# A change to a kernel

A Trainium2 kernel in raw Bass. Each change is traced through the code before it is run; then its result is given, and at the end why.

## The inputs

From the reference program:

~~~python
D_MODEL = 1024
BATCH = 1
SEQ = 256
DEPTH = 2
GRID_W = 64
CTX_LEN = 256
HEAD_DIM = 64
A_HEADS = (D_MODEL // HEAD_DIM) // 2
A_KV_HEADS = 2
A_WIDTH = A_HEADS * HEAD_DIM
B_HEADS = (D_MODEL // HEAD_DIM) // 2
B_WIDTH = B_HEADS * HEAD_DIM
DECAY_LORA = 64
ICLR_LORA = 64
GATE_LORA = 128
C_HEADS = D_MODEL // HEAD_DIM
C_KV_HEADS = 4
C_WIDTH = C_HEADS * HEAD_DIM
WINDOW = 128
Q_BLOCK = 128
D_FF = 2816
N_MOD = 9
ROPE_THETA = 10000.0
EPS = 1e-6
GN_EPS = 64e-5
NEG_BIG = -1e30
A_COLS = A_WIDTH + 2 * A_KV_HEADS * HEAD_DIM
A_SPLITS = (A_WIDTH, A_WIDTH + A_KV_HEADS * HEAD_DIM)
RWKV_COLS = 3 * B_WIDTH + 2 * DECAY_LORA + 2 * ICLR_LORA + GATE_LORA
RWKV_SPLITS = (B_WIDTH, 2 * B_WIDTH, 3 * B_WIDTH, 3 * B_WIDTH + 2 * DECAY_LORA,
               3 * B_WIDTH + 2 * DECAY_LORA + 2 * ICLR_LORA)
EVEN_COLS = A_COLS + RWKV_COLS
ODD_COLS = C_WIDTH + 2 * C_KV_HEADS * HEAD_DIM
ODD_SPLITS = (C_WIDTH, C_WIDTH + C_KV_HEADS * HEAD_DIM)
ATTN_QBLOCK = 128
def setup_inputs(seed=0):
    out = dict(first_inputs(seed))
    for name, value in second_inputs(seed + 1).items():
        if name != "x":
            out[name + "_2"] = value
    return out
def setup_inputs(seed=0):
    import zlib
    import numpy as np
    out = dict(_drawn_inputs(seed))
    spreads = {}
    factors = {'q_gain': 8.0,
     'k_gain': 8.0,
     'rwkv_w2': 4.206,
     'rwkv_k_k': 6.811,
     'rwkv_k_a': 4.948,
     'rwkv_gn_w': 8.0,
     'rwkv_gn_b': 8.0,
     'sink': 8.0,
     'l0_norm_2': 5.519,
     'l0_b_mod_2': 3.897,
     'l0_mla_q_norm_2': 8.0,
     'l0_mla_w_uq_2': 4.408,
     'l0_mla_kv_norm_2': 8.0,
     'l0_mlstm_conv_b_2': 64.0,
     'l0_mlstm_b_i_2': 63.922,
     'l0_mlstm_norm_2': 6.803,
     'l1_norm_2': 3.949,
     'l1_b_mod_2': 4.035,
     'l1_gla_norm_2': 8.0,
     'l1_na_rpb_2': 8.0}
    for name, (base, spread) in spreads.items():
        noise = np.random.default_rng([zlib.crc32(name.encode()), seed]).standard_normal(out[name].shape)
        drawn = base * np.exp(spread * noise) if base else spread * noise
        out[name] = __import__('jax').numpy.asarray(drawn.astype(out[name].dtype))
    for name, factor in factors.items():
        out[name] = (out[name] * factor).astype(out[name].dtype)
    return out
~~~

## The kernel

This version passes the check below. Parts that the changes do not touch are left out, as marked.

~~~python
from contextlib import ExitStack
import numpy as np
import concourse.bass as bass
from concourse import mybir
F32 = mybir.dt.float32
F32R = mybir.dt.float32r
BF16 = mybir.dt.bfloat16
ALU = mybir.AluOpType
ACT = mybir.ActivationFunctionType
AX = mybir.AxisListType
P = 128
D = 1024
# ... lines 13 to 17 left out
FT = DFF // P
# ... lines 19 to 23 left out
RING = 4
# ... lines 25 to 50 left out
def ffn_slabs(f):
    return [(f"ffn_in{f}", 4 * FT), (f"ffn_out{f}", len(OUT_PARTS) * KT)]
SLABS = [("mods", MOD_BATCHES[0][1]), *ffn_slabs(0), ("even_in", 21), ("even_out", KT), *ffn_slabs(1), *ffn_slabs(2),
         ("odd_in", 12), ("odd_out", KT), *ffn_slabs(3), ("l0_in", 30), ("mla_up", 6), ("l0_out", KT), ("l1_in", 29),
         ("l1_out", KT)]
SLAB_AT, N_SLABS = offsets(SLABS)
SPLIT_AT, _ = offsets([(stage, 2 * FT if stage.startswith("ffn_in") else n) for stage, n in SLABS
                              if not stage.startswith(("mods", "mla_up"))])
FIRST_SPLITS = [stage for stage in SPLIT_AT if not stage.startswith("ffn_out")]
VECTOR_SPLIT_AT, _ = offsets([(stage, n - 2 if stage in FIRST_SPLITS else n) for stage, (_, n) in SPLIT_AT.items()])
# ... lines 61 to 81 left out
    return sum(len(attention_units(which)) for which in ATTENTIONS[:a])
def build(nc, xin, ctx2, stream_k, stream_f, vecs, consts, tables, small, nabias, out):
    VO, NV = offsets(VECS)
    CO, NCST = offsets(CONSTS)
    TO, _ = offsets(TABLES)
    SO, NS = offsets(SMALL)
    with ExitStack() as ctx:
# ... lines 89 to 103 left out
        ring = sb("weight_ring", [P, RING, D])
# ... lines 105 to 119 left out
        def C(name, i=0, n=None):
            o, w = CO[name]
            return cst[:, o + i:o + i + (w if n is None else n)]
        def TAB(name, i=0, n=None):
# ... lines 124 to 126 left out
            return SPARE[:, :, :].rearrange("p a t -> p (a t)")[:, o + i:o + i + (w if n is None else n)]
# ... lines 128 to 144 left out
        slot_full = [sem(f"slot_full{i}") for i in range(RING)]
        slab_done = sem("slab_multiplied")
# ... lines 147 to 150 left out
        split_ready = sem("weights_lo_ready")
# ... lines 152 to 179 left out
        def take(pe, n, i=None, per=0):
            full = 16 * (n // RING + 1)
            pe.wait_ge(slot_full[n % RING], full if i is None else i * (16 * per // RING) + full)
            return ring[:, n % RING, :]
        def split_hi(act, place, n, words=D, i=None, per=0):
            w = take(act, n, i, per)
            act.activation(SPLIT[:, place % 2, 0, 0:words], w[:, 0:words], ACT.Copy).then_inc(hi_ready, 1)
        def split_lo(eng, place, n, count, words=D, ready=split_ready):
            eng.wait_ge(hi_ready, count)
            eng.tensor_tensor(SPLIT[:, place % 2, 1, 0:words], ring[:, n % RING, 0:words],
                              SPLIT[:, place % 2, 0, 0:words].bitcast(F32), ALU.subtract).then_inc(ready, 1)
        def first_slab(stage, k):
            return SLAB_AT[stage][0] + (2 * k if stage.startswith("ffn") else k)
        def first_splits_scalar(act, stage):
            names = list(SPLIT_AT)
            if stage != names[0]:
                last = names[names.index(stage) - 1]
                act.wait_ge(slab_done, sum(SLAB_AT[last]))
            for k in range(2):
                split_hi(act, k, first_slab(stage, k))
        def first_splits_gpsimd(pool, stage):
            for k in range(2):
                split_lo(pool, k, first_slab(stage, k), SPLIT_AT[stage][0] + k + 1, D, first_ready)
# ... lines 203 to 229 left out
        def halves_of(n):
            return [(h, ring[:, n % RING, h * T:(h + 1) * T]) for h in range(2)]
        def counted(i, c, step):
            return c if i is None else i * step + c
        def mod_firsts(act, n, before, i=None, per=0, buf=MODW2[0]):
            take(act, n, i, per)
            if before is not None:
                act.wait_ge(slab_done, counted(i, before + 1, per))
            for h, w in halves_of(n):
                act.activation(buf[:, h, 0, :], w, ACT.Copy).then_inc(mod_first, 1)
        def mod_seconds(act, n, q, i=None, buf=MODW2[0]):
            for h, w in halves_of(n):
                act.wait_ge(mod_rest, counted(i, 2 * q + h + 1, 8))
                act.activation(buf[:, h, 1, :], w, ACT.Copy).then_inc(mod_second, 1)
        def mod_split_scalar(act, n, q, before, i=None, per=0, buf=MODW2[0]):
            mod_firsts(act, n, before, i, per, buf)
            mod_seconds(act, n, q, i, buf)
        def mod_split_vector(dve, n, q, i=None, buf=MODW2[0]):
            for h, w in halves_of(n):
                dve.wait_ge(mod_first, counted(i, 2 * q + h + 1, 8))
                dve.tensor_tensor(w, w, buf[:, h, 0, :], ALU.subtract).then_inc(mod_rest, 1)
            for h, w in halves_of(n):
                dve.wait_ge(mod_second, counted(i, 2 * q + h + 1, 8))
                dve.tensor_tensor(buf[:, h, 2, :], w, buf[:, h, 1, :], ALU.subtract).then_inc(mod_third, 1)
        def mod_product(pe, q, cond, column, i=None, buf=MODW2[0]):
            out = pb[7][:, column:column + 6] if i is None else pb[7][:, bass.ds(i * 24 + column, 6)]
            for kt in range(KT):
                h = kt // (KT // 2)
                if kt % (KT // 2) == 0:
                    pe.wait_ge(mod_third, counted(i, 2 * q + h + 1, 8))
# ... lines 260 to 263 left out
            mm.then_inc(slab_done, 1)
        FIRST_MODS = MOD_BATCHES[0][1]
        def mods_scalar(act):
            for n in range(RING):
                mod_split_scalar(act, n, n, n - 2 if n >= 2 else None, buf=MODW2[n % 2])
            with act.Fori(0, FIRST_MODS // RING - 1) as i:
                for n in range(RING, 2 * RING):
                    mod_split_scalar(act, n, n, n - 2, i, RING, MODW2[n % 2])
# ... lines 272 to 280 left out
        def mods_tensor(pe):
            pe.wait_ge(parts_ready, 1)
            for n in range(RING):
                mod_product(pe, n, 0, 6 * n, buf=MODW2[n % 2])
            with pe.Fori(0, FIRST_MODS // RING - 1) as i:
                for n in range(RING, 2 * RING):
                    mod_product(pe, n, 0, 6 * n, i, MODW2[n % 2])
        def first_mods_vector(dve):
            for n in range(RING):
                mod_split_vector(dve, n, n, buf=MODW2[n % 2])
            with dve.Fori(0, FIRST_MODS // RING - 1) as i:
                for n in range(RING, 2 * RING):
                    mod_split_vector(dve, n, n, i, MODW2[n % 2])
        def mods_vector(dve, b, done):
            lo, hi = MOD_BATCHES[b]
            dve.wait_ge(slab_done, done)
# ... lines 297 to 302 left out
            for q in range(lo // KT, hi // KT):
                group = MODS[:, q * KT:(q + 1) * KT, :]
                if q in MOD_SCALES:
                    dve.tensor_scalar(group, group, 1.0, None, ALU.add)
                    if MOD_SCALES[q] is not None:
# ... lines 308 to 313 left out
        def square_tiles(act, cols, x_ready, x0):
            a, b = cols
            for kt in range(KT):
                if x_ready is not None:
# ... lines 318 to 394 left out
        def linear_tensor(pe, p):
            stage, n, norm = LINEARS[p]
            def product(m, i, run, cols):
                a, b = cols
                c = VECTOR_SPLIT_AT[stage][0] + run + m + 1
                pe.wait_ge(split_ready, c if i is None else i * 4 + c)
                c = linear_copies_before(p, m % 2) - 2 + (run + m) // 2 + 1
                pe.wait_ge(copied[m % 2], c if i is None else i * 2 + c)
# ... lines 403 to 407 left out
                mm.then_inc(slab_done, 1)
# ... lines 409 to 417 left out
        def linear_steps(eng, p, step):
            n, run = LINEARS[p][1], 0
            for r, (turns, cols) in enumerate(LINEAR_RUNS[p]):
                last = r == len(LINEAR_RUNS[p]) - 1
                if turns > last:
                    with eng.Fori(0, turns - last) as i:
# ... lines 424 to 428 left out
        def linear_out(m, i, a, b):
            return BIG[:, m, a:b] if i is None else BIG[:, bass.ds(i * 4 + m, 1), a:b].rearrange("p o t -> p (o t)")
        def linear_scalar(act, p):
            stage, n, _ = LINEARS[p]
            n0 = SLAB_AT[stage][0]
            def step(m, i, cols):
                a, b = cols
                act.wait_ge(slab_done, n0 + m + 1 if i is None else i * 4 + (n0 + m + 1))
                if i is not None or m + 2 < n:
# ... lines 438 to 441 left out
        def linear_vector(dve, p):
            stage, n, _ = LINEARS[p]
            n0, s0 = SLAB_AT[stage][0], SPLIT_AT[stage][0]
            def step(m, i, cols):
                a, b = cols
                if i is not None or m + 2 < n:
                    split_lo(dve, m, n0 + m + 2, s0 + m + 3 if i is None else i * 4 + (s0 + m + 3))
                if m % 2:
                    dve.wait_ge(slab_done, n0 + m + 1 if i is None else i * 4 + (n0 + m + 1))
                    dve.tensor_copy(linear_out(m, i, a, b), pb[m % 4][:, a:b]).then_inc(copied[1], 1)
            linear_steps(dve, p, step)
        def all_copied(eng, p, who):
            eng.wait_ge(copied[who], linear_copies_before(p + 1, who))
# ... lines 455 to 460 left out
        def residual_tensor(pe, r):
            stage, (a, b), _ = RESIDUALS[r]
            s0 = VECTOR_SPLIT_AT[stage][0]
            pe.wait_ge(first_ready, 2 * FIRST_SPLITS.index(stage) + 2)
            with pe.Fori(0, KT // 4) as i:
                for k in range(4):
                    pe.wait_ge(split_ready, i * 4 + (s0 + k + 1))
# ... lines 468 to 473 left out
                    mm.then_inc(slab_done, 1)
        def residual_scalar(act, r):
# ... lines 476 to 481 left out
            for m in range(2, KT):
                act.wait_ge(slab_done, n0 + m - 1)
                split_hi(act, m, n0 + m)
        def residual_vector(dve, r):
            stage, cols, gate = RESIDUALS[r]
            a, b = cols
            n0, s0 = SLAB_AT[stage][0], SPLIT_AT[stage][0]
# ... lines 489 to 492 left out
            for m in range(KT):
                if m + 2 < KT:
                    split_lo(dve, m, n0 + m + 2, s0 + m + 3)
                dve.wait_ge(slab_done, n0 + m + 1)
                add_tile(dve, cols, X[:, m, :], MODS[:, gate + m, :], pb[m % 4], mixer_added)
        HIDDEN, GATE = WORK[:, 17:19, :], WORK[:, 19, :]
        PER = 8
        def mods_before(f):
            return FIRST_MODS + 2 * FT * f
        def ffn_loop(eng, f, turn):
            n0, turns = SLAB_AT[f"ffn_in{f}"][0], FT // 2 - 1
            with eng.Fori(0, turns) as i:
                turn(i, n0, 0)
            turn(None, n0 + PER * turns, 2 * turns)
        def ffn_tensor(pe, f):
            a, b = FFNS[f][0]
            stage = f"ffn_in{f}"
            norm, s0 = (0, 2, 3, 5)[f], VECTOR_SPLIT_AT[stage][0]
            pe.wait_ge(mods_ready, f + 1)
            pe.wait_ge(first_ready, 2 * FIRST_SPLITS.index(stage) + 2)
            t = 0
            for turns, cond in FFN_RUNS[f]:
                t0, q0 = f * FT + t, mods_before(f) + 2 * t
                with pe.Fori(0, turns) as i:
                    for k in range(4):
                        pe.wait_ge(split_ready, i * 4 + (s0 + 2 * t + k + 1))
                        pe.wait_ge(hidden if k % 2 else gated, i * 2 + (t0 + k // 2 + 1))
                        for kt in range(KT):
                            if k == 0:
                                pe.wait_ge(input_split, norm * KT + kt + 1)
                            mm = split_product(pe, pb[k][:, a:b], k, kt, H_HI[:, kt, a:b], H_LO[:, kt, a:b], kt == 0,
                                               kt == KT - 1)
                        mm.then_inc(slab_done, 1)
                        mod_product(pe, q0 + k, cond, 6 * (2 * t + k), i)
                t += 2 * turns
            s0 = VECTOR_SPLIT_AT[f"ffn_out{f}"][0]
            pe.wait_ge(mods_ready, f + 2)
            with pe.Fori(0, KT // 4) as i:
                for k in range(4):
                    pe.wait_ge(ffn_added, i * 4 + (f * KT + k + 1))
                    t = 0
                    for part, n in enumerate(OUT_PARTS):
                        s = len(OUT_PARTS) * k + part
                        pe.wait_ge(split_ready, i * 4 * len(OUT_PARTS) + (s0 + s + 3))
                        for q in range(n):
                            if k == 0:
                                pe.wait_ge(hidden_split, f * FT + t + 1)
                            mm = split_product(pe, pb[4 + k][:, a:b], s, q, HID[:, t, a:b], HID[:, FT + t, a:b], t == 0,
                                               t == FT - 1)
                            t += 1
                        mm.then_inc(slab_done, 1)
        def out_slabs(f):
            n0 = SLAB_AT[f"ffn_out{f}"][0]
            return [(n0 + s, OUT_PARTS[s % len(OUT_PARTS)] * P) for s in range(len(OUT_PARTS) * KT)]
        def hidden_tile(t, i, a, b):
            return HID[:, t, a:b] if i is None else HID[:, bass.ds(i * 2 + t, 1), a:b].rearrange("p o t -> p (o t)")
        def ffn_scalar(act, f):
            a, b = FFNS[f][0]
            slabs = out_slabs(f)
            def turn(i, n, t):
                act.activation(warm[:, :], epsb[:, 0:1], ACT.Silu)
                for k in range(4):
                    j, with_mod = k // 2, i is not None or k < 3
                    q = mods_before(f) + 2 * t + k + 1
                    act.wait_ge(slab_done, counted(i, n + 2 * k + 1, PER))
                    if i is None and k >= 2:
                        split_hi(act, k, *slabs[k - 2])
                    else:
                        split_hi(act, k, n + 2 * k + 4, D, i, PER)
                    if with_mod:
                        mod_firsts(act, n + 2 * k + 3, n + 2 * k + 1, i, PER)
                    if k % 2:
                        act.wait_ge(hidden, counted(i, 2 + f * FT + t + j + 1, 2))
                        act.activation(hidden_tile(t + j, i, a, b), HIDDEN[:, j, a:b], ACT.Copy).then_inc(hidden_hi, 1)
                    if with_mod:
                        mod_seconds(act, n + 2 * k + 3, q, i)
                    if k % 2 == 0:
                        act.wait_ge(hidden, counted(i, 1 + f * FT + t + j + 1, 2))
                        act.activation(GATE[:, a:b], pb[2 * j][:, a:b], ACT.Silu).then_inc(gated, 1)
            n0 = SLAB_AT[f"ffn_in{f}"][0]
            act.wait_ge(input_split, ((0, 2, 3, 5)[f] + 1) * KT)
            mod_split_scalar(act, n0 + 1, mods_before(f), n0 - 1)
            ffn_loop(act, f, turn)
# ... lines 576 to 584 stand in the diff
                    if k % 2:
                        dve.drain()
# ... lines 587 to 596 stand in the diff
                        dve.wait_ge(hidden_hi, counted(i, f * FT + t + j + 1, 2))
                        dve.tensor_tensor(hidden_tile(FT + t + j, i, a, b), HIDDEN[:, j, a:b],
                                          hidden_tile(t + j, i, a, b).bitcast(F32), ALU.subtract).then_inc(hidden_split, 1)
            mod_split_vector(dve, SLAB_AT[f"ffn_in{f}"][0] + 1, mods_before(f))
            ffn_loop(dve, f, turn)
            mods_vector(dve, f + 1, SLAB_AT[f"ffn_out{f}"][0])
            for s in range(2, len(slabs) + 2):
                if s < len(slabs):
                    split_lo(dve, s, slabs[s][0], s1 + s + 1, slabs[s][1])
                if (s - 1) % len(OUT_PARTS) == 0:
                    kt = (s - 1) // len(OUT_PARTS) - 1
                    dve.wait_ge(slab_done, slabs[s - 2][0] + 1)
                    for q, p, r in segments((a, b)):
                        ins = dve.scalar_tensor_tensor(out=X[:, kt, p:r], in0=pb[4 + kt % 4][:, p:r],
                                                       scalar=MODS[:, gate + kt, q:q + 1], in1=X[:, kt, p:r],
                                                       op0=ALU.mult, op1=ALU.add)
                    ins.then_inc(ffn_added, 1)
        def attention_operands(which, t, b, qt):
            q0, nk = qt * P, (TC if qt < 2 else T)
            rows = slice(HD * b, HD * b + HD)
            if which == "even":
                pairs = [(BIG[rows, t, q0:q0 + P], BIG[rows, 4, 0:nk])]
                return pairs, nk, H[rows, t, q0:q0 + P], HD * b
            if which == "odd":
                pairs = [(BIG[rows, t, q0:q0 + P], BIG[rows, 8 + t // 4, 0:nk])]
                return pairs, nk, H[rows, t, q0:q0 + P], t // 4 * P + HD * b
            if which == "mla":
                rope = slice(64 * (1 - b), 64 * (1 - b) + 32)
                pairs = [(WORK[rows, 2 * t + b, q0:q0 + P], WORK[rows, 8 + t, 0:nk]),
                         (WORK[rope, 2 * t + b, q0:q0 + P], BIG[rope, 29, 0:nk])]
                return pairs, nk, H[rows, t, q0:q0 + P], t * P + HD * b
            pairs = [(BIG[rows, 8 + t, q0:q0 + P], BIG[rows, 12 + t, 0:nk])]
            return pairs, nk, H[rows, 4 + t, q0:q0 + P], t * P + HD * b
        score_bank = (pb[0], pb[1], pb[6])
        PROBS = WORK[:, 24:27, :]
        def attend_tensor(pe, a):
            which, u0 = ATTENTIONS[a], units_before(a)
            units = attention_units(which)
            n = len(units)
            pe.wait_ge(heads_ready, a + 1)
            pe.wait_ge(values_ready, a + 1)
            for it in range(n + 3):
                if it < n:
                    pairs, nk, _, _ = attention_operands(which, *units[it])
                    if it >= 3:
                        pe.wait_ge(probs_ready, u0 + it - 2)
                    for i, (q, k) in enumerate(pairs):
                        mm = pe.matmul(score_bank[it % 3][:, 0:nk], q, k, start=i == 0, stop=i == len(pairs) - 1)
                    mm.then_inc(scores_ready, 1)
                u = it - 2
                if 0 <= u < n:
                    nk = attention_operands(which, *units[u])[1]
                    pe.wait_ge(probs_scaled, u0 + u + 1)
                    if u >= 2:
                        pe.wait_ge(turned_copied, u0 + u - 1)
                    for i in range(nk // P):
                        mm = pe.transpose(pb[2 + u % 2][:, i * P:(i + 1) * P], PROBS[:, u % 3, i * P:(i + 1) * P],
                                          C("ident"))
                    mm.then_inc(probs_turned, 1)
                u = it - 3
                if 0 <= u < n:
                    _, nk, _, ch = attention_operands(which, *units[u])
                    b = units[u][1]
                    pe.wait_ge(turned_copied, u0 + u + 1)
                    if u >= 2:
                        pe.wait_ge(mixed_copied, u0 + u - 1)
                    for i in range(nk // P):
                        mm = pe.matmul(pb[4 + u % 2][HD * b:HD * b + HD, 0:P], WORK[:, 12 + i, ch:ch + HD],
                                       WORK[:, 22 + u % 2, i * P:(i + 1) * P], start=i == 0, stop=i == nk // P - 1)
                    mm.then_inc(mixed, 1)
        def attend_vector(dve, a):
            which, u0 = ATTENTIONS[a], units_before(a)
            units = attention_units(which)
            n = len(units)
            if which == "odd":
                dve.wait_ge(tables_loaded, 16 * 2)
            if which == "na":
                dve.wait_ge(tables_loaded, 16 * 4)
                dve.wait_ge(nab_loaded, 16)
            for it in range(n + 4):
                if it < n:
                    t, b, qt = units[it]
                    nk = attention_operands(which, t, b, qt)[1]
                    sc, st = score_bank[it % 3], stat[:, it % 3, :]
                    dve.wait_ge(scores_ready, u0 + it + 1)
                    if which in ("odd", "na"):
                        mask = TAB("wmask" if which == "odd" else "namask", (qt - 2) * TC, TC)
                        dve.tensor_tensor(sc[:, TC:T], sc[:, TC:T], mask, ALU.add)
                        dve.drain()
# ... lines 686 to 826 left out
        def mla_heads_scalar(act):
# ... lines 828 to 836 left out
            for h in range(8):
                act.wait_ge(slab_done, UP0 + h // 2 + 1)
                act.activation(WORK[:, h, :], pb[h][:, :], ACT.Copy, scale=96 ** -0.5).then_inc(q_copied, 1)
            act.wait_ge(slab_done, UP0 + 5)
# ... lines 841 to 846 left out
        def mla_heads_tensor(pe):
# ... lines 848 to 856 left out
            for n in range(4):
                w = take(pe, UP0 + n)
# ... lines 859 to 864 left out
                mm.then_inc(slab_done, 1)
            for n in range(2):
                w = take(pe, UP0 + 4 + n)
# ... lines 868 to 872 left out
                mm.then_inc(slab_done, 1)
# ... lines 874 to 879 left out
        def mla_heads_vector(dve):
# ... lines 881 to 887 left out
            dve.wait_ge(slab_done, UP0 + 6)
# ... lines 889 to 1114 left out
        def wkv_scalar(act):
# ... lines 1116 to 1120 left out
            def decays(g):
                AL_, _, KA_ = FACTORS[g % 2]
# ... lines 1123 to 1479 left out
        def readout_scalar(act, k):
            h0, o0, z0, (a, b), _ = READOUTS[k]
            if o0 is not None:
# ... lines 1483 to 1499 left out
        def readout_vector(dve, k):
# ... lines 1501 to 1503 left out
            if o0 is not None:
# ... lines 1505 to 1771 left out
            mlstm_vector(dve)
            readout_vector(dve, 0)
            residual_vector(dve, 2)
            norm_vector(dve, 7)
            linear_vector(dve, 3)
            attend_vector(dve, 3)
            gla_vector(dve)
            readout_vector(dve, 1)
            residual_vector(dve, 3)
            gain_norm_vector(dve, 1)
        @block.scalar
        def _(act):
            setup_scalar(act)
            mods_scalar(act)
            inputs_scalar(act)
            norm_scalar(act, 0, "ffn_in0")
            ffn_scalar(act, 0)
            norm_scalar(act, 1, "even_in", ffn_added, 4 + 1)
            linear_scalar(act, 0)
            even_heads_scalar(act)
            attend_scalar(act, 0)
            wkv_features_scalar(act)
            wkv_scalar(act)
            wkv_readout_scalar(act)
            residual_scalar(act, 0)
            norm_scalar(act, 2, "ffn_in1", mixer_added, 4 + 1)
            ffn_scalar(act, 1)
            norm_scalar(act, 3, "ffn_in2", ffn_added, 4 + KT + 1)
            ffn_scalar(act, 2)
            norm_scalar(act, 4, "odd_in", ffn_added, 4 + 2 * KT + 1)
            linear_scalar(act, 1)
            odd_heads_scalar(act)
            attend_scalar(act, 1)
            residual_scalar(act, 1)
            norm_scalar(act, 5, "ffn_in3", mixer_added, 4 + KT + 1)
            ffn_scalar(act, 3)
            gain_norm_scalar(act, 0, ffn_added, 4 + 3 * KT + 1)
            act.wait_ge(ctx2_loaded, 16)
            norm_scalar(act, 6, "l0_in", scaled, GAIN_NORMS[0][2] * KT + 1)
            linear_scalar(act, 2)
            mla_heads_scalar(act)
            attend_scalar(act, 2)
            mlstm_scalar(act)
            readout_scalar(act, 0)
            residual_scalar(act, 2)
            norm_scalar(act, 7, "l1_in", mixer_added, 4 + 2 * KT + 1)
            linear_scalar(act, 3)
            na_heads_scalar(act)
            attend_scalar(act, 3)
            gla_scalar(act)
            readout_scalar(act, 1)
            residual_scalar(act, 3)
            gain_norm_scalar(act, 1, mixer_added, 4 + 3 * KT + 1)
        def load_table(pool, first, last, stage):
            a, b = TO[first][0], sum(TO[last])
            pool.wait_ge(slab_done, sum(SLAB_AT[stage]))
            pool.dma_start(SPARE[:, :, :].rearrange("p a t -> p (a t)")[:, 3 * T:3 * T + b - a], tables[:, a:b])\
                .then_inc(tables_loaded, 16)
        @block.gpsimd
        def _(pool):
            pool.wait_ge(mod_third, 2 * RING)
            pool.dma_start(X[:, :, :], xin).then_inc(loaded, 16)
            pool.dma_start(cst[:, :], consts).then_inc(loaded, 16)
            pool.dma_start(smallw[:, :], small).then_inc(loaded, 16)
            first_splits_gpsimd(pool, "ffn_in0")
            add_squares_gpsimd(pool, NORMS[1][0], NORMS[1][4])
            first_splits_gpsimd(pool, "even_in")
            load_table(pool, "reset", "ident64", "even_in")
            wkv_features_gpsimd(pool)
            wkv_gpsimd(pool)
            first_splits_gpsimd(pool, "even_out")
            add_squares_gpsimd(pool, NORMS[2][0], NORMS[2][4])
            first_splits_gpsimd(pool, "ffn_in1")
            add_squares_gpsimd(pool, NORMS[3][0], NORMS[3][4])
            first_splits_gpsimd(pool, "ffn_in2")
            add_squares_gpsimd(pool, NORMS[4][0], NORMS[4][4])
            first_splits_gpsimd(pool, "odd_in")
            load_table(pool, "wmask", "wmask", "odd_in")
            first_splits_gpsimd(pool, "odd_out")
            pool.wait_ge(scaled, 5 * KT)
# ... lines 1852 to 1857 stand in the diff
            mlstm_gpsimd(pool)
            first_splits_gpsimd(pool, "l0_out")
            add_squares_gpsimd(pool, NORMS[7][0], NORMS[7][4])
            first_splits_gpsimd(pool, "l1_in")
            load_table(pool, "namask", "namask", "l1_in")
            na_heads_gpsimd(pool)
            first_splits_gpsimd(pool, "l1_out")
            add_squares_gpsimd(pool, LAT, GAIN_NORMS[1][2])
        @block.sync
        def _(sp):
            sp.dma_start(vec[:, :], vecs).then_inc(vectors_loaded, 16)
            def last_read(n):
                stage = [name for name, (at, _) in SLAB_AT.items() if at <= n][-1]
                q = n - SLAB_AT[stage][0]
                if stage == "mods":
                    return mod_third, 2 * (q + 1), 2 * RING
                if stage.startswith("ffn_in") and q % 2:
                    return mod_third, 2 * (mods_before(int(stage[-1])) + q // 2 + 1), RING
                if stage in SPLIT_AT and stage not in FIRST_SPLITS:
                    return split_ready, VECTOR_SPLIT_AT[stage][0] + q + 3, RING
                if stage in SPLIT_AT:
                    each = 2 if stage.startswith("ffn") else 1
                    if q // each < 2:
                        return first_ready, 2 * FIRST_SPLITS.index(stage) + q // each + 1, 0
                    return split_ready, VECTOR_SPLIT_AT[stage][0] + q // each + 1, RING // each
                return slab_done, n + 1, RING
            def load(n, src, i=None):
                if n >= RING:
                    left, count, step = last_read(n - RING)
                    sp.wait_ge(left, count if i is None else i * step + count)
                sp.dma_start(ring[:, n % RING, 0:src.shape[-1]], src).then_inc(slot_full[n % RING], 16)
            row = 0
            for stage, count in SLABS:
                n = SLAB_AT[stage][0]
                if stage.startswith("ffn_out"):
                    for s in range(count):
                        m, part = divmod(s, len(OUT_PARTS))
                        t = sum(OUT_PARTS[:part])
                        load(n + s, stream_f[int(stage[-1]) * KT + m, :, t * P:(t + OUT_PARTS[part]) * P])
                    continue
                first = min(count, RING if n == 0 else 2 * RING)
                for k in range(first):
                    load(n + k, stream_k[row + k])
                turns = (count - first) // RING
                if turns:
                    with sp.Fori(0, turns) as i:
                        for k in range(first, first + RING):
                            load(n + k, stream_k[bass.ds(i * RING + (row + k), 1), :, :].rearrange("o p c -> (o p) c"), i)
                for k in range(first + turns * RING, count):
                    load(n + k, stream_k[row + k])
                row += count
            sp.wait_ge(scaled, 10 * KT)
            sp.dma_start(out, X[:, :, TC:T]).then_inc(stored, 16)
            sp.wait_ge(stored, 16)
def shape_constants():
    p, f = np.arange(P)[:, None], np.arange(P)[None, :]
    c = {"ident": p == f, "ones": np.ones((P, P)), "blk": p // HD == f // HD, "ident64": p % 64 == np.arange(64)[None, :]}
    rot = np.zeros((P, P))
    for i in range(0, P, 2):
        rot[i + 1, i], rot[i, i + 1] = -1, 1
    rotm = np.zeros((P, P))
    for base in (0, 16, 64, 80):
        for i in range(base, base + 8):
            rotm[i + 8, i], rotm[i, i + 8] = -1, 1
    c |= {"rot": rot, "rotm": rotm}
    sel_i, sel_f = np.zeros((P, 64)), np.zeros((P, 64))
    for d in range(2):
        for h in range(4):
            sel_i[32 + 8 * d + h, 32 * d + h] = 1
            sel_f[32 + 8 * d + 4 + h, 32 * d + h] = 1
    c |= {"sel_i": sel_i, "sel_f": sel_f}
    up = [(p // (2 * b) == f // (2 * b)) & (p % (2 * b) < b) & (f % (2 * b) >= b) for b in LEVELS]
    chunk = p // CHUNK == f // CHUNK
    c |= {"mu": np.concatenate(up, 1), "ml": np.concatenate([u.T for u in up], 1), "su": chunk & (p < f),
          "sl": chunk & (p > f), "iu": chunk & (p <= f), "il": chunk & (p >= f),
          "nu": np.where(p <= f, 0, NEG), "nl": np.where(p >= f, 0, NEG)}
    t = np.arange(TC)
    row, col = (t // GRID_W).astype(np.float32), (t % GRID_W).astype(np.float32)
    inv = np.float32(10000.0) ** (-np.arange(16, dtype=np.float32) / np.float32(16))
    ang = np.concatenate([row[:, None] * inv, col[:, None] * inv], 1).T
# ... lines 1938 to 1957 left out
def lay_out(a):
# ... lines 1959 to 1979 left out
    ffn(0, a["ffn_in"][0, 0], a["ffn_out"][0, 0])
# ... lines 1981 to 1984 left out
    ffn(1, a["ffn_in"][0, 1], a["ffn_out"][0, 1])
    ffn(2, a["ffn_in"][1, 0], a["ffn_out"][1, 0])
# ... lines 1987 to 1989 left out
    ffn(3, a["ffn_in"][1, 1], a["ffn_out"][1, 1])
# ... lines 1991 to 2052 left out
~~~

## The check

Each version is built for the chip and then run in the instruction-level simulator with its race detector on. The run must end, and the outputs must be finite and agree with the reference within bounds. A version can fail by a data race, a semaphore race, a deadlock, NaN or inf, wrong values, a read of memory that it has not written, or a refusal by the build. The simulator fills memory that was never written with NaN and refuses most reads of bytes that still belong to an earlier tile.

## Change 1, to the kernel above

~~~diff
--- before.py
+++ after.py
@@ -576,9 +576,21 @@
             for s in range(2, len(slabs)):
                 act.wait_ge(slab_done, slabs[s - 2][0] + 1)
                 split_hi(act, s, *slabs[s])
+        GPSIMD_SPLITS = (3,)
+        def next_lo(eng, f, i, n, t, k):
+            if i is None and k >= 2:
+                m, words = out_slabs(f)[k - 2]
+                split_lo(eng, k, m, SPLIT_AT[f"ffn_out{f}"][0] + k - 1, words)
+            else:
+                split_lo(eng, k, n + 2 * k + 4, counted(i, SPLIT_AT[f"ffn_in{f}"][0] + 2 * t + k + 3, 4))
+        def ffn_gpsimd(pool, f):
+            def turn(i, n, t):
+                for k in range(4):
+                    next_lo(pool, f, i, n, t, k)
+            ffn_loop(pool, f, turn)
         def ffn_vector(dve, f):
             (a, b), gate = FFNS[f]
-            slabs, s0, s1 = out_slabs(f), SPLIT_AT[f"ffn_in{f}"][0], SPLIT_AT[f"ffn_out{f}"][0]
+            slabs, s1 = out_slabs(f), SPLIT_AT[f"ffn_out{f}"][0]
             def turn(i, n, t):
                 for k in range(4):
                     j = k // 2
@@ -587,10 +599,8 @@
                         dve.wait_ge(slab_done, counted(i, n + 2 * k + 1, PER))
                         dve.wait_ge(gated, counted(i, 2 + f * FT + t + j + 1, 2))
                         dve.tensor_tensor(HIDDEN[:, j, a:b], GATE[:, a:b], pb[k][:, a:b], ALU.mult).then_inc(hidden, 1)
-                    if i is None and k >= 2:
-                        split_lo(dve, k, slabs[k - 2][0], s1 + k - 1, slabs[k - 2][1])
-                    else:
-                        split_lo(dve, k, n + 2 * k + 4, counted(i, s0 + 2 * t + k + 3, 4))
+                    if f not in GPSIMD_SPLITS:
+                        next_lo(dve, f, i, n, t, k)
                     if i is not None or k < 3:
                         mod_split_vector(dve, n + 2 * k + 3, mods_before(f) + 2 * t + k + 1, i)
                     if k % 2:
@@ -1852,6 +1862,7 @@
             pool.dma_start(X[:, :, 0:TC], ctx2).then_inc(ctx2_loaded, 16)
             add_squares_gpsimd(pool, NORMS[5][0], NORMS[5][4])
             first_splits_gpsimd(pool, "ffn_in3")
+            ffn_gpsimd(pool, 3)
             add_squares_gpsimd(pool, LAT, GAIN_NORMS[0][2])
             first_splits_gpsimd(pool, "l0_in")
             load_table(pool, "cosme", "sinmk", "l0_in")
~~~

### Trace

1. Hunks, in order.
   - Hunk 1 adds `GPSIMD_SPLITS = (3,)`, `next_lo` and `ffn_gpsimd`. `next_lo` holds the two `split_lo` calls of the old vector turn. It reads `ring` and `SPLIT[:, place % 2, 0]`, writes `SPLIT[:, place % 2, 1]`, waits on `hi_ready` and increments `split_ready`. `s0` is dropped from `ffn_vector`.
   - Hunk 2 makes VectorE skip those splits for f = 3.
   - Hunk 3 calls `ffn_gpsimd(pool, 3)` after `first_splits_gpsimd(pool, "ffn_in3")` and before `add_squares_gpsimd(pool, LAT, ...)`.
   - No PSUM bank, shape or buffer is added.

2. Operands and names. GpSimd runs `tensor_tensor` subtract on SBUF `ring` and `SPLIT`. This is the form `first_splits_gpsimd` already issues with D words, and no PSUM operand appears, which the Trainium skill forbids on GpSimd. `s0` was used in the moved call `counted(i, s0 + 2 * t + k + 3, 4)`, and `next_lo` now reads `SPLIT_AT[f"ffn_in{f}"][0]` itself. `s1` and `slabs` remain in `ffn_vector` for the later loop.

3. Trip counts. FT = 2816/128 = 22, so `turns = 22 // 2 - 1 = 10`, plus one peeled turn. Eleven turns of four give 44 splits. Since `ffn_in3` has 44 splits and two go to `first_ready`, 42 belong to `ffn_in3` and the last two (peeled turn, k = 2 and 3) are `ffn_out3` slabs 0 and 1. GpSimd therefore takes slabs 0 and 1 of `ffn_out3`. VectorE takes slabs 2 onward in `for s in range(2, len(slabs) + 2)`.

4. Numbering of `split_ready`. Let V be `VECTOR_SPLIT_AT["ffn_out3"][0]`. TensorE waits for slab s at `s0 + s + 3`, and `last_read` for `ffn_out` also uses `+ q + 3`. For residuals, slab m ≥ 2 is waited at VS+m+1 while its increment is number m-1 of the stage. Both forms agree only if `split_ready` stands two above the `VECTOR_SPLIT_AT` totals. The increments that give the two are in left-out lines. So slab 0 is increment V+3, slab 1 is V+4 and slab 2 is V+5.

5. Handover from VectorE to GpSimd at the start. Could a GpSimd increment precede the last `odd_out` increment from VectorE? The first GpSimd split waits `hi_ready` for `ffn_in3` slab n+4. ScalarE writes that after `slab_done` n+1, the first `ffn_in3` product. Before that, TensorE ran `residual_tensor`, whose last wait is `i * 4 + (s0 + k + 1)` = VS+8: all six `odd_out` splits plus the two. TensorE's queue order carries that to `slab_done`, so this handover is closed.

6. Inside the loop, first trip i = 0, k = 0. ScalarE writes place 0 hi after `slab_done` n+1, when the product that read place 0 is over. GpSimd writes place 0 lo after that hi. TensorE of trip i = 0, k = 2 waits VS+3, which is the first GpSimd increment. In a middle trip, i = 5, k = 1, the `hi_ready` count is SPLIT_AT+4+20, matching ScalarE's one increment per slab. All increments here come from one engine and are posted on completion, so counts stay exact. Sync reloads an even `ffn_in3` slot on the same counts.

7. Removed wait on VectorE. It no longer waits `hi_ready` in the turn. Its `mod_split_vector` waits `mod_first` and `mod_second` itself and touches odd slabs, while GpSimd touches even ones. The slots differ, so no conflict arises there.

8. Could GpSimd deadlock? Its splits depend only on `hi_ready`, which ScalarE posts without needing anything GpSimd does later. `add_squares_gpsimd(pool, LAT, ...)` comes after the two `ffn_out3` splits. No cycle shows in the printed lines.

9. Handover from GpSimd back to VectorE. Is the slab 1 split by GpSimd finished before VectorE posts slab 2?
   - VectorE, after `ffn_loop`, runs `mods_vector(dve, f + 1, SLAB_AT["ffn_out3"][0])`, which waits `slab_done` for all `ffn_in3` products. Those products need no split of `ffn_out3`.
   - Then `split_lo(dve, 2, ...)` waits `hi_ready` at s1+3.
   - ScalarE posts that after `act.wait_ge(slab_done, slabs[0][0] + 1)`, and after its own slab 1 hi.
   - `slab_done` for slab 0 follows TensorE's wait on V+3, the GpSimd slab 0 split.
   - Nothing in this chain names GpSimd's slab 1 split. `hi_ready` for slab 1 lets GpSimd start it but does not show that it ended.

10. Other routes to that order. Slab 2's hi needs its load, whose slot was held by `ffn_in3` q = 86, so sync waits for the split with q // 2 = 43: GpSimd's k = 1, again before slab 1. TensorE's slab 0 also waits `mods_ready`, `ffn_added` and `hidden_split`; the printed VectorE lines behind the hidden tiles and modulation wait on `slab_done`, `mod_first`, `mod_second`, `hidden_hi` and `gated`, none of them on this GpSimd split. Earlier, VectorE issued slabs 1 and 2 on its own in-order queue, and this order was lost with the move.

11. Consequence. With V+3 reached, the next increment can be GpSimd's slab 1 or VectorE's slab 2. TensorE's wait `s0 + 1 + 3` = V+4 can be met by either. If slab 2 comes first, TensorE reads `SPLIT[:, 1, 1]` before GpSimd wrote it, and sync's `load` of slab 5 (also waiting V+4) can overwrite `ring` slot 1 while GpSimd reads it. By likely timing GpSimd's single split finishes before TensorE's whole slab 0 product, so the values would probably stay right. The order is nevertheless not enforced.

12. Weighing. The ambiguous wait at V+4 is structural on every schedule; the data race on `SPLIT` or `ring` follows from it and wrong values would need unusual timing. Operands, counts and the first handover hold. The forecast is that the detector rejects `split_ready` at the GpSimd to VectorE handover in `ffn_out3`, as a semaphore race.

Verdict before the run: it fails with a semaphore race (chance of passing: 6 in 100).

### Result

The version failed with a semaphore race.

~~~text
SemaphoreRace: DVE (I-12898) increments semaphore 119:weights_lo_ready from 285 to 286 and is not ordered after SP (I-19143)'s wait for it >= 285, which can be met by Pool (I-18386) (incremented it to 285) and also by this update: on hardware the wait may pass after either.
~~~

## Trying a fix

Steps 9 to 11 found it: VECTOR_SPLIT_AT["ffn_out3"][0] is 281, likely taking three OUT_PARTS, so Pool's 285 is slab 1, DVE's 286 slab 2, and SP's wait for 285 guards the load of slab 5. VectorE must wait for 285 before slab 2.

~~~diff
--- before.py
+++ after.py
@@ -611,4 +611,6 @@
             ffn_loop(dve, f, turn)
             mods_vector(dve, f + 1, SLAB_AT[f"ffn_out{f}"][0])
+            if f in GPSIMD_SPLITS:
+                dve.wait_ge(split_ready, VECTOR_SPLIT_AT[f"ffn_out{f}"][0] + 4)
             for s in range(2, len(slabs) + 2):
                 if s < len(slabs):
~~~

The new wait puts DVE's 286 and every later increment after Pool's 285, so SP's and TensorE's waits for 285 mean slab 1. Pool's slab 1 needs only ScalarE's hi half and earlier products, none of which needs VectorE's slab 2, so no deadlock appears. The first handover stays closed by step 5. What remains is an ordering in left-out lines that the removed hi_ready waits had supplied. Chance of passing: 90 in 100.

The patched version passed the check.

The run confirms that the handover at 285 was the fault and that the new wait lets the detector accept it, with no deadlock; it ran in the simulator, not on a chip. The patch cures the fault and keeps the move to GpSimd. It gives up only the chance for VectorE to split slab 2 before GpSimd has finished slab 1. `OUT_PARTS` is defined in a left-out line; that it has three parts was inferred, and the message's numbers fit it.

## Why change 1 failed

For a wait for at least a count, an increment that the wait did not count is safe when it is ordered after the wait, or after the increments that the wait counted. The message and the settled behaviour of such waits give this rule. Before the change, VectorE's one queue supplied the second kind of order.

A chip could be harmed. The Trainium skill's big-picture page says that engines synchronize only through semaphores, so TensorE could read a low part that GpSimd had not yet written for slab 1, or the load could overwrite slab 1 under GpSimd. Timing probably hides it, which was not run.

The trace in hindsight. The forecast before the run was right. Step 9 decided it: "Nothing in this chain names GpSimd's slab 1 split". Step 11 named the reported SP wait.

Step 11 is false in one detail, "`ring` slot 1". The slabs before `ffn_out3` sum to 1 modulo 4 (21 + 8 + 12 + 8 = 49, the rest multiples of four), so slab 1 lies in slot 2.

Step 7's "GpSimd touches even ones" and "The slots differ" also fail once. In the peeled turn, k = 3, GpSimd splits `ffn_out3` slab 1, which is 89 slabs after the start of `ffn_in3` and shares the slot of modulation slab 85. The wait on `mod_third` before that load keeps the two apart, so the step's conclusion stands.

Step 4 rested on left-out lines for the two extra increments; the message's counts fit its numbering. Step 5 named TensorE's wait but not SP's last `odd_out` wait, which the same order covers. SP's queue closes that too, because slab 4 of `ffn_in3` is loaded after it.

The possible data race named in step 11 is gone from the patched version, where only GpSimd can raise the count to V+4.

To carry over. When part of a run of increments on one semaphore moves to another engine, check at each handover that the next engine's first increment is ordered after the previous engine's last increment, or else, for each wait that it could help to meet, after that wait or after the increments that the wait counts. Order after the wait one count earlier is not enough.
